# A change to a kernel

A Trainium2 kernel in raw Bass. Each change is traced through the code before it is run; then its result is given, and at the end why.

## The inputs

From the reference program:

~~~python
D_MODEL = 1024
BATCH = 1
SEQ = 512
DEPTH = 1
D_MIX = D_MODEL
D_LRU = D_MIX // 2
LRU_HEADS = 8
LRU_HEAD_DIM = D_LRU // LRU_HEADS
CONV_WIDTH = 4
LRU_C = 8.0
D_FOURIER = D_MIX - D_LRU
FOURIER_GROUPS = 4
FOURIER_GROUP_DIM = D_FOURIER // FOURIER_GROUPS
D_IN_PROJ = 2 * D_LRU + D_FOURIER
N_EXPERTS = 16
CAPACITY_FACTOR = 2
D_FF_EXPERT = 2 * D_MODEL
EPS = 1e-6
CHUNK = 64
LEFT_CHUNKS = 8
BAND_CHUNKS = LEFT_CHUNKS + 1
BAND = BAND_CHUNKS * CHUNK
N_HEADS = 8
HEAD_DIM = 64
ATTN_WIDTH = N_HEADS * HEAD_DIM
MAX_REL = 128
N_REL = CHUNK + MAX_REL
ATTN_SCALE = 1.0 / math.sqrt(HEAD_DIM)
NEG_INF = -1e30
SSM_WIDTH = 512
SSM_GROUP = 16
SSM_GROUPS = SSM_WIDTH // SSM_GROUP
SSM_STATE = 64
DT_MIN = 0.001
DT_MAX = 0.1
NORM_EPS = 1e-6
IN_COLS = 4 * ATTN_WIDTH + 2 * SSM_WIDTH + 2 * D_MODEL
SPLITS = list(np.cumsum([ATTN_WIDTH, ATTN_WIDTH, ATTN_WIDTH, ATTN_WIDTH, SSM_WIDTH, SSM_WIDTH, D_MODEL])[:])
_drawn_inputs = setup_inputs
def setup_inputs(seed=0):
    out = dict(first_inputs(seed))
    for name, value in second_inputs(seed + 1).items():
        if name != "x":
            out[name + "_2"] = value
    return out
def setup_inputs(seed=0):
    import zlib
    import numpy as np
    out = dict(_drawn_inputs(seed))
    spreads = {}
    factors = {'norm1_g': 3.136,
     'conv_b': 2.914,
     'lru_ba_f': 8.0,
     'lru_bx_f': 8.0,
     'lru_ba_b': 8.0,
     'lru_bx_b': 8.0,
     'norm2_g': 3.665,
     'normf_g': 2.712,
     'norm_gain_2': 8.0,
     'rel_bias_2': 8.0,
     'ssm_a_re_2': 64.0,
     'ssm_a_im_2': 64.0,
     'ssm_log_dt_2': 64.0,
     'ssm_b_re_2': 64.0,
     'ssm_b_im_2': 64.0,
     'ssm_c_re_2': 64.0,
     'ssm_c_im_2': 64.0,
     'b_glu_2': 53.947,
     'gate_bias_2': 40.359,
     'final_gain_2': 7.792}
    for name, (base, spread) in spreads.items():
        noise = np.random.default_rng([zlib.crc32(name.encode()), seed]).standard_normal(out[name].shape)
        drawn = base * np.exp(spread * noise) if base else spread * noise
        out[name] = __import__('jax').numpy.asarray(drawn.astype(out[name].dtype))
    for name, factor in factors.items():
        out[name] = (out[name] * factor).astype(out[name].dtype)
    return out
~~~

## The kernel

This version passes the check below. Parts that the changes do not touch are left out, as marked.

~~~python
from contextlib import ExitStack
import numpy as np
import concourse.bass as bass
from concourse import mybir
f32, f32r = mybir.dt.float32, mybir.dt.float32r
ALU = mybir.AluOpType
ACT = mybir.ActivationFunctionType
AX = mybir.AxisListType.X
P = 128
S = 512
D = 1024
TT = S // P
KT = D // P
LRU = D // 2
CT = LRU // P
CONV = 4
CONV_LEFT = CONV // 2
NE = 16
CAP = 2 * S // NE
# ... lines 20 to 29 left out
GRP, SG, NS = 32, 16, 64
T8 = P // SG
NCH = S // T8
# ... lines 33 to 41 left out
UNIT = 2048
RING = 12
RING2 = 3
B1_UNITS = 12
WIDE = 2 * UNIT
E_UNITS = 12
WIDE_RING = RING // 2
EARLY = 3
# ... lines 50 to 54 left out
TINY = -float(np.finfo(np.float32).tiny)
# ... lines 56 to 60 left out
COLS = [("g1", KT), ("g2", KT), ("gb2", KT), ("conv_w", CONV * CT), ("conv_b", CT),
# ... lines 62 to 75 left out
        self.bank_full, self.unit_used = bank_full, unit_used
# ... lines 77 to 94 left out
def build(nc, x, cols_d, cst_d, wbd_d, w_in, dft_s, earlier_d, w_out, w_gate, w_up, w_down, gf_d, w_in2, relp,
          bc_d, w_glu, w_ao, w_so, w_out2, gfin_d, out, u_dram, y_dram, x_dram, l_dram):
    with ExitStack() as ctx:
        base = (nc.sbuf_base + 31) // 32 * 32
        ends = {}
        def area(name, off, *shape, parts=P, dtype=f32):
            n = int(np.prod(shape))
            assert off >= 0 and off + n <= SBUF, (name, off + n)
            ends[name] = off + -(-n // 8) * 8
            v = nc.alloc_sbuf_tensor_at(name, [P, n], dtype, offset=base + 4 * off)[0:parts, :]
            if len(shape) == 1:
                return v
            letters = "abcd"[:len(shape)]
            return v.rearrange(f"p ({' '.join(letters)}) -> p {' '.join(letters)}",
                               **dict(zip(letters[1:], shape[1:])))
        def area_r(name, off, *shape):
            return area(name, off, *shape, dtype=f32r)
        def flat(v):
            return v.rearrange("p a b -> p (a b)")
        ring = [area(f"ring{s}", s * UNIT, UNIT) for s in range(RING)]
        ring_r = [area_r(f"ring{s}_r", s * UNIT, UNIT) for s in range(RING)]
        wide = [area(f"wide{s}", s * WIDE, WIDE) for s in range(WIDE_RING)]
        xres = area("xres", RING * UNIT, TT, D)
        nrm = area("nrm", ends["xres"], TT, D)
        hT = area("hT", ends["nrm"], KT, S)
        hT_hi = area_r("hT_hi", ends["nrm"], KT, S)
        hT_lo = area_r("hT_lo", ends["xres"], KT, S)
        added, turned_rows = nrm, xres
        hT_lo2 = area_r("hT_lo2", RING * UNIT, KT, S)
        extra = area("extra", ends["xres"], WIDE)
# ... lines 125 to 135 stand in the diff
        def col(name, i=0, n=1):
            return cols[:, COL[name] + i:COL[name] + i + n]
        mixT = area("mixT", Z, 2 * CT, S)
# ... lines 139 to 156 stand in the diff
        mid_lo = area_r("mid_lo", ends["mid_hi"], CT, P)
        aff = area("aff", Z, TT, NE + 2)
        posT = area("posT", ends["aff"], TT, NE + 2)
        sel = area("sel", ends["posT"], TT, CAP)
        gsel = area("gsel", ends["sel"], TT, 2, CAP)
        gselT = area("gselT", ends["gsel"], TT, P)
# ... lines 163 to 167 left out
        eo = area("eo", ends["actT"], 512)
# ... lines 169 to 173 left out
        slot_x2 = area("slot_x2", 11 * UNIT, 512)
        chosenT = area_r("chosenT", ends["gsel"], S)
        slot_hi, slot_lo = (area_r(n, ends["th"] + i * 512, 512) for i, n in enumerate(("slot_hi", "slot_lo")))
        lent = area("lent", ends["xinT"], WIDE)
# ... lines 178 to 189 stand in the diff
        zaT = area("zaT", 3 * UNIT, CT, S)
        zsT = area("zsT", 11 * UNIT, CT, S)
        gaT = area("gaT", 6 * UNIT, KT, S)
        assert ends["gaT"] <= RING * UNIT
        hi_b2 = [ring_r[s] for s in B2_HI]
        att_a = area("att_a", ends["xres"], 10 * P)
        att_b = area("att_b", ends["att_a"], 6 * P)
        att_c = area("att_c", 8 * UNIT, 4 * P)
# ... lines 198 to 216 left out
        hbd = area("hbd", ends["ybuf"], 2, CGP, 2, NCH)
        tmp = area("tmp", ends["hbd"], 2, 512)
        wext = area("wext", ends["tmp"], 2, CGP, P)
        wc = area("wc", ends["wext"], 2, CGP, (T8 + 1) * SG)
# ... lines 221 to 227 stand in the diff
        za_hi = area_r("za_hi", ends["pT"], CT, S)
        y_hi = area_r("y_hi", ends["za_hi"], CT, S)
        ga_hi = area_r("ga_hi", ends["pT"], KT, S)
        ys_hi = area_r("ys_hi", ends["bbd"], CT, S)
        za_lo, y_lo, ys_lo, ga_lo = (area_r(f"{n}_lo", ends[n] - w * S, w, S)
                                     for n, w in (("zaT", CT), ("qT", CT), ("kT", CT), ("gaT", KT)))
        assert ends["ga_hi"] <= ends["bbd"]
# ... lines 235 to 250 left out
        unit_used = sem("unit_used")
# ... lines 252 to 258 left out
        cols_in, cst_in, gf_in, rel_in = sem("cols_in"), sem("cst_in"), sem("gf_in"), sem("rel_in")
        bc_in, gfin_in = sem("bc_in"), sem("gfin_in")
        dve_step, act_step, pool_step = sem("dve_step"), sem("act_step"), sem("pool_step")
        square_sum, root_mean, normed = sem("square_sum"), sem("root_mean"), sem("normed")
        folded = sem("folded")
        pad_zero, halves, lam_ln, k_ready = (
            sem("pad_zero"), sem("halves"), sem("lam_ln"), sem("k_ready"))
        swap_in, decay_ready, gate_squared = sem("swap_in"), sem("decay_ready"), sem("gate_squared")
        conv_ready, acts_ready, m2_ready, root_ready, lru_done = (
            sem("conv_ready"), sem("acts_ready"), sem("m2_ready"), sem("root_ready"), sem("lru_done"))
        gelu_in, gelu_tanh, gt_free = sem("gelu_in"), sem("gelu_tanh"), sem("gt_free")
        soft_in, soft_out, aff_ready, pos_ready = (
            sem("soft_in"), sem("soft_out"), sem("aff_ready"), sem("pos_ready"))
        earlier_in, sel_ready, gsel_ready, tanh_ready, act_ready = (
            sem("earlier_in"), sem("sel_ready"), sem("gsel_ready"), sem("tanh_ready"), sem("act_ready"))
# ... lines 274 to 391 left out
        def read(name, ins):
            ins.then_inc(bank_read[jobs.bank(name)], 1)
# ... lines 394 to 414 left out
        split_tiles = [f"{n}{k}" for n, w in (("xT", KT), ("four", 2), ("mix", CT), ("lru", CT), ("yT", KT), ("za", CT), ("y", CT),
                                              ("ys", CT), ("ga", KT)) for k in (Y_ORDER if n == "yT" else range(w))]
# ... lines 417 to 425 left out
        def high_stands(eng, tile):
            eng.wait_ge(hi_ready, split_tiles.index(tile) + 1)
        def both_stand(eng, tile):
            if tile in jobs.of:
                was_read(eng, tile)
            else:
                eng.wait_ge(lo_ready, in_sbuf.index(tile) + 1)
# ... lines 433 to 448 left out
        def _(sp):
            def load(unit, src, inner):
                s = slot_of(unit)
                if unit >= MOE_END:
# ... lines 453 to 455 left out
                    sp.wait_ge(unit_used, last + 1)
                    if v == SLOT8_BACK:
                        sp.wait_ge(*jobs.end(f"pv{PAIRS - 1}"))
                sp.dma_start(view(unit, inner), src).then_inc(ring_full[s], 16)
            for t in range(TT):
                sp.dma_start(xres[:, t, :], x[t * P:(t + 1) * P, :]).then_inc(x_in[t], 16)
            w_in_k = w_in.rearrange("(k p) n -> p k n", p=P)
            top_rows, rest_rows = slice(0, KT // 2), slice(KT // 2, KT)
            sp.dma_start(view(0, 256)[:, top_rows, :], w_in_k[:, top_rows, 0:256]).then_inc(ring_full[0], 16)
            sp.dma_start(view(0, 256)[:, rest_rows, :], w_in_k[:, rest_rows, 0:256]).then_inc(rest_in, 16)
# ... lines 466 to 470 left out
            sp.dma_start(ring[W_DFT][:, 0:NDFT], dft_s).then_inc(ring_full[W_DFT], 16)
            w_out_m = w_out.rearrange("(m p) n -> p m n", p=P)
            load(8, w_out_m[:, 4:6, :], D)
            sp.wait_ge(unit_used, 5)
            load(9, w_out_m[:, 6:8, :], D)
            load(10, w_out_m[:, 0:2, :], D)
            def load_halves(e, m, dst, arrived, i):
                if m < KT:
                    w, j = (w_gate, w_up)[m % 2], m // 2
                    src = w[bass.ds(e, 1), 2 * j * P:(2 * j + 2) * P, :].rearrange("a (p i) n -> p (a i n)", i=2)
                else:
                    j = m - KT
                    src = w_down[bass.ds(e, 1), 4 * j * P:(4 * j + 4) * P, :].rearrange("a (p i) n -> p (a i n)", i=4)
                sp.wait_ge(half_used[i], 1)
                sp.dma_start(dst[:, 0:UNIT], src[:, 0:UNIT]).then_inc(half_full[i], 16)
                sp.wait_ge(unit_used, B1_UNITS + i + 1)
                sp.dma_start(dst[:, UNIT:WIDE], src[:, UNIT:WIDE]).then_inc(arrived, 16)
            def load_expert(e, m, dst, arrived, parts=False):
                if m < KT:
                    w, j = (w_gate, w_up)[m % 2], m // 2
                    src = w[bass.ds(e, 1), 2 * j * P:(2 * j + 2) * P, :].rearrange("a (p i) n -> p (a i n)", i=2)
                else:
                    j = m - KT
                    src = w_down[bass.ds(e, 1), 4 * j * P:(4 * j + 4) * P, :].rearrange("a (p i) n -> p (a i n)", i=4)
                    if parts and j == 2:
                        sp.dma_start(dst[:, 0:2 * D], src[:, 0:2 * D]).then_inc(down_rows[2], 16)
                        dst, src = dst[:, 2 * D:], src[:, 2 * D:]
                    elif parts:
                        sp.dma_start(dst[:, 0:2 * D], src[:, 0:2 * D]).then_inc(down_rows[0], 16)
                        sp.dma_start(dst[:, 2 * D:3 * D], src[:, 2 * D:3 * D]).then_inc(down_rows[1], 16)
                        dst, src = dst[:, 3 * D:], src[:, 3 * D:]
                sp.dma_start(dst, src).then_inc(arrived, 16)
            def load_first(n):
                q = place(n)
                load_expert(0, n, moe_ring[q], moe_full[q])
            sp.wait_ge(unit_used, 7)
            load_first(0)
            sp.wait_ge(unit_used, 8)
# ... lines 509 to 515 stand in the diff
            load_first(3)
            load_first(4)
            sp.wait_ge(unit_used, 11)
            load_first(6)
# ... lines 520 to 530 stand in the diff
                    for m in range(E_UNITS):
                        n = (r + 1) * E_UNITS + m
                        q = place(n)
                        if first and q == MOE_RING + 1:
                            load_halves(r + 1, m, moe_ring[1], moe_full[1], 1)
                            continue
                        if first:
                            sp.wait_ge(unit_used, B1_UNITS + before_in_ring[q - MOE_RING] + 1)
                        else:
                            sp.wait_ge(unit_used, i * (TURN * E_UNITS) + (B1_UNITS + n - MOE_RING + 1))
# ... lines 541 to 548 left out
            for u, c in enumerate(order):
# ... lines 550 to 554 left out
                if u == RING2 - 1:
                    for t in range(TT):
                        sp.wait_ge(between, t + 1)
                        sp.dma_start(x_dram[t * P:(t + 1) * P, :], added[:, t, :]).then_inc(x_saved, 16)
            sp.wait_ge(x_saved, 16 * TT)
            sp.wait_ge(slot_x2_out, 16)
            sp.wait_ge(*jobs.end(f"pv{PAIRS - 1}"))
            sp.dma_start(added, x_dram.rearrange("(t p) n -> p t n", p=P)).then_inc(x_back, 16)
# ... lines 563 to 567 left out
            for o in range(2 * TT):
                t, h = o // 2, slice(o % 2 * 512, o % 2 * 512 + 512)
                sp.wait_ge(final_ready, o + 1)
                sp.dma_start(out[t * P:(t + 1) * P, h], added[:, t, h]).then_inc(stored, 16)
            sp.wait_ge(stored, 16 * 2 * TT)
        @block.tensor
        def _(pe):
# ... lines 575 to 780 left out
            def expert(e, turn, r, final=False):
# ... lines 782 to 844 left out
                for j in range(4):
                    parts, two = final and j == 3, final and j == 2
# ... lines 847 to 1039 left out
        def _(act_e):
            steps = [0]
            def link(ins):
                steps[0] += 1
# ... lines 1044 to 1049 stand in the diff
                for t in range(TT):
                    act_e.wait_ge(x_in[t], 16)
                    act_e.activation(nrm[:, t, :], xres[:, t, :], ACT.Square, scale=D ** -0.5,
# ... lines 1053 to 1060 stand in the diff
                    tile_hi(hT_hi[:, k, :], bank[k][:, :], scale=col(gain, k))
            def copy_out(name, dst, src=None):
                full(act_e, name)
                read(name, act_e.activation(dst, bank[jobs.bank(name)][:, :] if src is None else src, ACT.Copy))
            def weights_hi(unit):
                loaded(act_e, unit)
                if unit == 9:
                    act_e.wait_ge(unit_used, 6)
# ... lines 1069 to 1075 stand in the diff
                    s = B2_HI[unit - M]
                    act_e.wait_ge(unit_used, last_of[s // 2] + 1)
                elif unit > M:
                    act_e.wait_ge(unit_used, unit - 1)
                act_e.activation(hi_of(unit), used(unit, ring[slot_of(unit)]), ACT.Copy).then_inc(w_hi, 1)
# ... lines 1081 to 1089 stand in the diff
            link(act_e.activation(kneg, kneg, ACT.Exp, scale=-1.0))
            act_e.activation(kneg, kneg, ACT.Ln, bias=1.0).then_inc(lam_ln, 1)
            act_e.wait_ge(pad_zero, 1)
            def project_out(n):
                copy_out(f"in{n}", lrux[:, n, CONV_LEFT:CONV_LEFT + S] if n < CT else mixT[:, n if n < 8 else n - 8, :])
            def gates(c):
                if c == 0:
                    act_e.wait_ge(k_ready, 1)
                for d in range(2):
                    tile = gt[:, d, :, :]
                    if c:
                        act_e.wait_ge(gt_free, c)
                    for j in range(2):
# ... lines 1103 to 1109 stand in the diff
                                     bias=kpos[:, k:k + 1])
                    act_e.activation(tile[:, 3, :], tile[:, 0, :], ACT.Tanh, scale=kneg[:, k:k + 1],
                                     bias=kneg[:, k:k + 1]).then_inc(decay_ready, 1)
                    act_e.wait_ge(decay_ready, 2 * c + d + 1)
                    act_e.activation(tile[:, 0, :], tile[:, 2, :], ACT.Square).then_inc(acts_ready, 1)
            def roots_of(c):
                for d in range(2):
                    act_e.wait_ge(m2_ready, 2 * c + d + 1)
                    act_e.activation(gt[:, d, 3, :], gt[:, d, 3, :], ACT.Sqrt).then_inc(root_ready, 1)
# ... lines 1119 to 1123 left out
            def gelu_tanhs(c):
                act_e.wait_ge(gelu_in, c + 1)
                act_e.activation(lrux[:, c, 0:S], lrux[:, c, 0:S], ACT.Tanh, scale=GELU_C * GELU_A).then_inc(gelu_tanh, 1)
            def gate_out(c):
# ... lines 1128 to 1130 left out
                act_e.activation(lrux[:, c, 0:S], mixT[:, c, :], ACT.Square).then_inc(gate_squared, 1)
# ... lines 1132 to 1174 left out
            for c in range(CT):
                act_e.wait_ge(lru_done, c + 1)
                tile_hi(mix_hi[c], mixT[:, c, :])
            weights_hi(11)
            for t in range(TT):
# ... lines 1180 to 1187 left out
                if t:
                    act_e.wait_ge(square_sum, TT + t)
                else:
                    act_e.wait_ge(lru_done, CT)
                act_e.activation(squares, xres[:, t, :], ACT.Square,
# ... lines 1193 to 1198 stand in the diff
            copy_out("scoreT", score, bank[jobs.bank("scoreT")][0:NE, :])
            act_e.wait_ge(bank_full[0], moe_told[0] - 1)
            act_e.activation(first_rows, bank[0][:, :], ACT.Copy).then_inc(bank_read[0], 1)
            full(act_e, "posT")
            read("posT", act_e.activation(posT[:, :, 0:NE], bank[jobs.bank("posT")][:, 0:TT * NE].rearrange("p (t e) -> p t e", t=TT),
                                          ACT.Copy))
            def expert(e, final=False):
# ... lines 1206 to 1220 left out
                act_e.wait_ge(unit_used, e * E_UNITS + (B1_UNITS + KT - 1))
                for b in range(2):
                    act_e.activation(th[:, b, :], bank[1 + b][:, :], ACT.Tanh, scale=0.5).then_inc(tanh_ready, 1)
# ... lines 1224 to 1232 left out
                if not final:
                    act_e.wait_ge(unit_used, e * E_UNITS + (B1_UNITS + E_UNITS))
                    act_e.activation(eo, bank[7][:, :], ACT.Copy).then_inc(bank_read[7], 1)
# ... lines 1236 to 1242 left out
            act_e.wait_ge(unit_used, last_of[B2_HI[0] // 2] + 1)
            act_e.activation(hi_of(M)[:, 0:UNIT // 2], ring[slot_of(M)][:, 0:UNIT // 2], ACT.Copy)
            act_e.wait_ge(slot_root, 1)
            act_e.activation(slot_hi, th[:, 0, :], ACT.Copy, scale=stat[:, 50:51]).then_inc(slot_high, 1)
            act_e.activation(hi_of(M)[:, UNIT // 2:UNIT], ring[slot_of(M)][:, UNIT // 2:UNIT], ACT.Copy).then_inc(w_hi, 1)
# ... lines 1248 to 1250 left out
            act_e.activation(prep[:, 0, :], col("log_dt", 0, GP), ACT.Exp).then_inc(prep_exp, 1)
            act_e.wait_ge(prep_in, 2)
            act_e.activation(prep[:, 3, :], prep[:, 1, :], ACT.Exp).then_inc(prep_exp, 1)
            act_e.activation(prep[:, 4, :], prep[:, 1, :], ACT.Exp, scale=float(T8)).then_inc(prep_exp, 1)
            act_e.wait_ge(sin_arg, 1)
            act_e.activation(prep[:, 7, :], prep[:, 5, :], ACT.Sin, scale=0.5).then_inc(prep_sin, 1)
# ... lines 1257 to 1277 left out
            for i in range(STEPS):
# ... lines 1279 to 1290 left out
                for n in range(2):
                    name, g = f"gate{2 * i + n}", 2 * i + n
                    full(act_e, name)
                    src = bank[jobs.bank(name)][:, :]
                    if g < 2 * CT:
                        dst = (zaT if g < CT else zsT)[:, g % CT, :]
                        if g == CT:
                            act_e.wait_ge(slot_x2_out, 16)
                        act_e.activation(dst, src, ACT.Tanh, scale=0.5).then_inc(th_ready, 1)
                    else:
                        j = g - 2 * CT
# ... lines 1302 to 1308 stand in the diff
                        for h in (i - 1, i):
                            name = f"probT{h}_{b}"
                            copy_out(name, pTs[h % 2][:, at:at + w], bank[jobs.bank(name)][:, 0:w])
                if i % 2 == 0 and 0 < i < HEADS:
# ... lines 1313 to 1323 left out
                if i in (GELU_STEP, GELU_STEP + 1):
                    cs = range(2 * (i - GELU_STEP), 2 * (i - GELU_STEP) + 2)
                    for c in cs:
                        act_e.wait_ge(ygelu_in, c + 1)
                        act_e.activation(tmp[:, c % 2, :], tmp[:, c % 2, :], ACT.Tanh, scale=GELU_C).then_inc(ytanh, 1)
# ... lines 1329 to 1332 left out
            weights_hi(M + 22)
            for n in range(CT):
                name = f"glu{n}"
                if n == 0:
# ... lines 1337 to 1343 stand in the diff
                tile_hi(ys_hi[:, c, :], ysT[:, c, :])
            for u in range(24, 27):
                weights_hi(M + u)
            for d in range(KT):
# ... lines 1348 to 1352 left out
            for o in range(2 * TT):
                was_read(act_e, f"fin{o}")
                h = slice(o % 2 * 512, o % 2 * 512 + 512)
                act_e.activation(turned_rows[:, o // 2, h], added[:, o // 2, h], ACT.Square, scale=D ** -0.5,
                                 accum_out=stat[:, 40 + o:41 + o]).then_inc(square_sum, 1)
                if o % 2:
                    t = o // 2
                    act_e.wait_ge(half_sum, t + 1)
                    act_e.wait_ge(square_sum, 2 * TT + o + 1)
                    act_e.activation(stat[:, 52 + t:53 + t], stat[:, 40 + o:41 + o], ACT.Sqrt,
                                     bias=stat[:, 48 + t:49 + t]).then_inc(deviation, 1)
        @block.gpsimd
        def _(pool):
            steps = [0]
            def link(ins):
                steps[0] += 1
                ins.then_inc(pool_step, 1)
                pool.wait_ge(pool_step, steps[0])
            def roots(n0, count0):
                for t in range(TT):
                    pool.wait_ge(square_sum, count0 + t + 1)
# ... lines 1374 to 1377 left out
            pool.memset(lrux, 0.0).then_inc(pad_zero, 1)
            link(pool.memset(stat[:, 62:63], -0.5))
            def swap(c):
                pool.wait_ge(conv_ready, c + 1)
                if c:
                    full(pool, f"lru{c - 1}_3")
                for a in range(2):
# ... lines 1385 to 1392 stand in the diff
            for t in range(TT):
                c, g = stat[:, 28 + t:29 + t], stat[:, 36 + t:37 + t]
                pool.wait_ge(x_sums, t + 1)
                link(pool.tensor_scalar(c, stat[:, 24 + t:25 + t], 1.0, EPS, ALU.mult, ALU.add))
# ... lines 1397 to 1415 left out
            pool.indirect_dma_start(x_dram.rearrange("t (a c) -> (t a) c", a=2),
                                    bass.IndirectOffsetOnAxis(ap=slot_row, axis=0), slot_x2, None).then_inc(slot_x2_out, 16)
# ... lines 1418 to 1474 left out
            for t in range(TT):
                c = stat[:, 48 + t:49 + t]
                pool.wait_ge(square_sum, 2 * TT + 2 * t + 1)
                pool.tensor_scalar(c, stat[:, 40 + 2 * t:41 + 2 * t], 1.0, EPS, ALU.mult, ALU.add).then_inc(half_sum, 1)
        @block.vector
        def _(dve):
            steps = [0]
            def link(ins):
                steps[0] += 1
                ins.then_inc(dve_step, 1)
                dve.wait_ge(dve_step, steps[0])
            def tt(out_, a, b, op):
                return dve.tensor_tensor(out_, a, b, op)
# ... lines 1488 to 1498 left out
            def tile_lo(tile, dst, src, hi):
                high_stands(dve, tile)
                tt(dst, src, hi, ALU.subtract).then_inc(lo_ready, 1)
            def scaled_lo(prefix, gain, ks, low):
                for k in ks:
                    if prefix == "xT" and k >= 3 * KT // 4:
                        full(dve, f"{prefix}{KT - 1}")
                    high_stands(dve, f"{prefix}{k}")
# ... lines 1507 to 1519 stand in the diff
            dve.wait_ge(rest_high, 1)
# ... lines 1521 to 1528 stand in the diff
            link(dve.tensor_scalar(kpos, col("lam", 0, 2 * CT), 0.0, None, ALU.min))
            link(tt(kpos, kpos, kneg, ALU.subtract))
            link(dve.tensor_scalar(kpos, kpos, LRU_C / 2, None, ALU.mult))
            dve.tensor_scalar(kneg, kpos, -1.0, None, ALU.mult).then_inc(k_ready, 1)
            def convolved(c):
                was_read(dve, f"in{c}")
                o = conv[:, c, :]
                link(dve.tensor_scalar(o, lrux[:, c, 0:S], col("conv_w", c), col("conv_b", c), ALU.mult, ALU.add))
# ... lines 1537 to 1541 left out
            def recurrence_inputs(c):
                for d in range(2):
                    dve.wait_ge(acts_ready, 2 * c + d + 1)
                    stt(gt[:, d, 3, :], gt[:, d, 0, :], 1.0, gt[:, d, 3, :], ALU.add, ALU.mult).then_inc(m2_ready, 1)
# ... lines 1546 to 1548 left out
            def recurrence_scans(c):
# ... lines 1550 to 1556 left out
                tt(conv[:, c, :], gt[:, 0, 0, :], gt[:, 1, 0, :], ALU.add).then_inc(gt_free, 1)
# ... lines 1558 to 1573 left out
            def gated_lru(c):
                dve.wait_ge(gelu_tanh, c + 1)
                link(stt(mixT[:, c, :], lrux[:, c, 0:S], 1.0, mixT[:, c, :], ALU.add, ALU.mult))
                stt(mixT[:, c, :], mixT[:, c, :], 0.5, conv[:, c, :], ALU.mult, ALU.mult).then_inc(lru_done, 1)
            def gelu_cubes():
                for c in range(CT):
                    dve.wait_ge(gate_squared, c + 1)
                    g = lrux[:, c, 0:S]
                    stt(g, g, 1.0 / GELU_A, mixT[:, c, :], ALU.add, ALU.mult).then_inc(gelu_in, 1)
# ... lines 1583 to 1668 left out
            def gated(e):
                return tt(gsel, sel.unsqueeze(2).to_broadcast([P, TT, 2, CAP]),
                          aff[:, :, bass.ds(e, 1)].unsqueeze(3).to_broadcast([P, TT, 2, CAP]), ALU.mult)
# ... lines 1672 to 1680 left out
            dve.wait_ge(earlier_in, 16)
            full(dve, "row0")
            for t in range(TT):
                last = dve.scalar_tensor_tensor(counted, bank[jobs.bank("row0")][:, :], aff[:, t, 0:1],
                                                earlier[:, (TT - 1 - t) * P:(TT - 1 - t) * P + S], ALU.subtract, ALU.is_gt,
                                                accum_out=stat[:, 24 + t:25 + t])
                if t < TT - 1:
                    link(last)
            read("row0", last)
            was_read(dve, "row0")
# ... lines 1691 to 1697 stand in the diff
            gathered()
            top_scores(range(2, CAP // 8))
# ... lines 1700 to 1705 stand in the diff
            def slot_products(e, factor=0.5):
                for b in range(2):
                    dve.wait_ge(tanh_ready, 2 * e + (b + 1))
                    stt(th[:, b, :], th[:, b, :], 1.0, bank[1 + b][:, :], ALU.add, ALU.mult).then_inc(bank_read[1 + b], 1)
                dve.wait_ge(unit_used, e * E_UNITS + (B1_UNITS + KT))
# ... lines 1711 to 1713 left out
            def expert(e, plain=False, first=False):
# ... lines 1715 to 1718 left out
                dve.wait_ge(sel_ready, e + 2)
                if plain:
                    dve.tensor_copy(gsel, sel.unsqueeze(2).to_broadcast([P, TT, 2, CAP])).then_inc(gsel_ready, 1)
                else:
                    gated(e + 1).then_inc(gsel_ready, 1)
                filled(0, 0)
                if not plain:
                    dve.wait_ge(gsel_ready, e + 2)
                    select(e + 2).then_inc(sel_ready, 1)
# ... lines 1728 to 1746 left out
            for t in range(TT):
                for b in SCATTER[2 * t:2 * t + 2]:
                    dve.wait_ge(bank_read[b], LAST * EU[b] + moe_uses[b])
                tt(turned_rows[:, t, :], added[:, t, :], gfb, ALU.mult).then_inc(gained, 1)
# ... lines 1751 to 1755 left out
            for t in range(TT):
                dve.wait_ge(x_root, t + 1)
                stt(added[:, t, :], added[:, t, :], stat[:, 28 + t:29 + t], gfb, ALU.mult, ALU.mult).then_inc(between, 1)
# ... lines 1759 to 1943 left out
            def scores_out(p, a):
                h = 2 * p + a
                for q in range(TT):
                    b, at = SCORE_AT[a, q]
                    name, nk, dst = f"score{p}_{b}", (q + 1) * P, att_tile(a, q)
                    full(dve, name)
                    src = bank[jobs.bank(name)][:, at:at + nk]
# ... lines 1951 to 1965 left out
            for i in range(STEPS):
# ... lines 1967 to 1983 left out
                for n in range(2):
                    g = 2 * i + n
                    if g < 2 * CT:
                        name = f"gate{g}"
                        dst = (zaT if g < CT else zsT)[:, g % CT, :]
# ... lines 1989 to 2021 left out
                read(name, dve.tensor_scalar(tmp[:, 0, :], bank[jobs.bank(name)][:, :], 0.5, col("b_glu", c),
                                             ALU.mult, ALU.add))
# ... lines 2024 to 2070 left out
def lay_out(i):
# ... lines 2072 to 2082 left out
    parts = {
        "g1": tiles(f["norm1_g"]), "g2": tiles(f["norm2_g"]), "gb2": tiles(f["norm_gain_2"][0]),
        "conv_w": tiles(f["conv_w"].reshape(-1)), "conv_b": tiles(f["conv_b"]),
        "bias_lru": np.concatenate([tiles(f[n]) for n in ("lru_ba_f", "lru_bx_f", "lru_ba_b", "lru_bx_b")], 1),
        "lam": np.concatenate([tiles(f["lru_lam_f"]), tiles(f["lru_lam_b"])], 1),
        "b_glu": tiles(f["b_glu_2"][0]), "gate_b": tiles(f["gate_bias_2"][0]),
# ... lines 2089 to 2096 left out
    cols = np.concatenate([parts[n] for n, _ in COLS], 1).astype(np.float32)
# ... lines 2098 to 2112 left out
    earlier = np.where(np.arange(S + (TT - 1) * P) <= (TT - 1) * P + np.arange(P)[:, None], TINY, 0.0).astype(np.float32)
# ... lines 2114 to 2121 left out
def kernel(**inputs):
# ... lines 2123 to 2126 left out
    for name, a in lay_out(inputs).items():
        a = np.ascontiguousarray(a)
        arrays[f"in_{name}"] = a
        args.append(nc.dram_tensor(f"in_{name}", a.shape, mybir.dt.from_np(a.dtype), kind="ExternalInput").ap())
    args.append(nc.dram_tensor("out", (S, D), f32, kind="ExternalOutput").ap())
    args.append(nc.dram_tensor("u_scratch", (LRU, T8, NCH), f32, kind="Internal").ap())
    args.append(nc.dram_tensor("y_scratch", (LRU, T8, NCH), f32, kind="Internal").ap())
    args.append(nc.dram_tensor("x_scratch", (S, D), f32, kind="Internal").ap())
    args.append(nc.dram_tensor("l_scratch", (CT, P, (2 * T8 - 1) * SG), f32, kind="Internal").ap())
# ... lines 2136 to 2138 left out
~~~

## The check

Each version is built for the chip and then run in the instruction-level simulator with its race detector on. The run must end, and the outputs must be finite and agree with the reference within bounds. A version can fail by a data race, a semaphore race, a deadlock, NaN or inf, wrong values, a read of memory that it has not written, or a refusal by the build. The simulator fills memory that was never written with NaN and refuses most reads of bytes that still belong to an earlier tile. The race detector takes semaphore waits and drains, with what follows from them, as order. Queue order serves between TensorE's matmuls and transposes, except in the row-tile case below; on another engine it does not order a compute instruction's write after an earlier compute instruction's read, whatever the distance. It also counts as data races, when nothing orders them, two engines on one PSUM bank and 32-partition quadrant, reads included; two matmuls from different row tiles of one tiling mode into one bank and quadrant; and two Pool instructions in which different Q7 cores both read or both write the same 16 partitions, the cores being counted from each operand's start partition. A wait on an engine's compute instruction covers its earlier compute instructions. Most reads of SBUF or PSUM bytes last written under another tensor's name are refused, padding included.

## Change 1, to the kernel above

~~~diff
--- before.py
+++ after.py
@@ -125,11 +125,9 @@
         cols = area("cols", ends["hT"], NCOLS)
         cst = area("cst", ends["cols"], NCST)
         stat = area("stat", ends["cst"], 64)
-        hbias = area("hbias", ends["stat"], 4 * CT + 3 * KT)
-        kpos = area("kpos", ends["hbias"], 2 * CT)
-        kneg = area("kneg", ends["kpos"], 2 * CT)
+        hbias = area("hbias", ends["stat"], 3 * KT)
         eps = stat[:, 63:64]
-        slot_row = area("slot_row", ends["kneg"], 1, dtype=mybir.dt.uint32)
+        slot_row = area("slot_row", ends["hbias"], 1, dtype=mybir.dt.uint32)
         Z = ends["slot_row"]
         ident, dft, slotrow = cst[:, 0:P], cst[:, P:3 * P], cst[:, 3 * P:3 * P + CAP]
         group_of = cst[:, 3 * P + CAP:NCST]
@@ -139,18 +137,24 @@
         lrux = area("lrux", ends["mixT"], CT, S + CONV)
         conv = area("conv", ends["lrux"], CT, S)
         gt = area("gt", ends["conv"], 2, 4, S)
-        ring.append(area("ring12", ends["conv"], UNIT))
-        ring_r.append(area_r("ring12_r", ends["conv"], UNIT))
-        hi_b1 = [ring_r[9], ring_r[5], ring_r[11], area_r("hi_out", ends["conv"] + UNIT, UNIT)]
-        squares = area("squares", ends["lrux"], D)
-        earlier = area("earlier", ends["squares"], S + (TT - 1) * P)
-        assert ends["earlier"] <= ends["conv"]
+        xT = [area("xT_a", ends["mixT"], KT // 2, S), area("xT_b", ends["mixT"] + KT // 2 * S, KT // 2, S)]
+        ring.append(area("ring12", ends["xT_b"], UNIT))
+        ring_r.append(area_r("ring12_r", ends["xT_b"], UNIT))
+        last_early = area("early1", ends["ring12"], WIDE)
+        squares = area("squares", ends["early1"], D)
+        earlier = area("earlier", ends["early1"], S + (TT - 1) * P)
+        top = area("top", ends["earlier"], 8, parts=NE)
+        gfb = area("gfb", ends["early1"], D)
+        hi_b1 = [ring_r[9], ring_r[5], ring_r[11], area_r("hi_out", ends["nrm"] + CT * S, UNIT)]
         mix_hi = [hT_hi[:, g, :] for g in range(CT)] + [area_r(f"mix_hi{g}", 3 * UNIT + g * S, S) for g in range(CT)]
         mix_lo = area_r("mix_lo", Z, 2 * CT, S)
         hi_dft = area_r("hi_dft", ends["gt"], NDFT)
         fold = area("fold", ends["hi_dft"], CT, HALF)
         sin_part = area("sin_part", ends["hi_dft"], CT, HB)
         swapped = area("swapped", max(ends["fold"], ends["sin_part"]), S)
+        gate_bias = area("gate_bias", ends["swapped"], 4 * CT)
+        kpos = area("kpos", ends["gate_bias"], 2 * CT)
+        kneg = area("kneg", ends["kpos"], 2 * CT)
         four_hi = area_r("four_hi", 0, 2, 2, CT, P)
         four_lo = area_r("four_lo", ends["four_hi"], 2, 2, CT, P)
         mid_hi = area_r("mid_hi", ends["four_lo"], CT, P)
@@ -178,12 +182,10 @@
         assert ends["lent"] == ends["eo"]
         first_rows = area("first_rows", ends["gsel"], 512)
         early = [area(f"early{EARLY - 1}", ends["nrm"], WIDE)]
-        late = [area(f"early{i}", ends["eo"] + i * WIDE, WIDE) for i in range(EARLY - 1)]
-        early += late[::-1]
-        score = area("score", ends[f"early{EARLY - 2}"], S, parts=NE)
-        rank = area("rank", ends["score"], S, parts=NE)
-        top = area("top", ends["rank"], 8, parts=NE)
-        xT = [area("xT_a", ends["mixT"], KT // 2, S), area("xT_b", ends["gt"], KT // 2, S)]
+        early += [last_early, area("early0", ends["eo"], WIDE)]
+        assert ends["early0"] <= ends["ring12"]
+        score = area("score", ends["sel"], S, parts=NE)
+        rank = area("rank", ends["gsel"], S, parts=NE)
         qT = area("qT", 0 * UNIT, CT, S)
         kT = area("kT", 1 * UNIT, CT, S)
         v_s = area("v_s", 2 * UNIT, TT, LRU)
@@ -221,7 +223,6 @@
         st = area("st", ends["wc"], 2, CGP, P)
         toep = area("toep", ends["st"], CG, P)
         gsT = area("gsT", ends["tmp"], KT, S)
-        gfb = area("gfb", ends[f"early{EARLY - 2}"], D)
         prep = area("prep", ends["wext"], 24, GP)
         prot = area("prot", ends["prep"], 2, GP, NCH // 2)
         assert ends["gsT"] <= ends["toep"] and ends["prot"] <= ends["toep"]
@@ -509,7 +510,10 @@
             load_first(1)
             load_expert(0, EXTRA, extra, extra_full)
             sp.wait_ge(gt_free, CT)
+            high_stands(sp, f"lru{CT - 1}")
+            both_stand(sp, f"lru{CT - 1}")
             load(11, w_out_m[:, 2:4, :], D)
+            load_first(8)
             sp.wait_ge(unit_used, 9)
             load_first(2)
             sp.wait_ge(unit_used, 10)
@@ -520,11 +524,9 @@
             sp.wait_ge(unit_used, B1_UNITS)
             load_first(7)
             sp.wait_ge(*jobs.end("logitT"))
-            load_first(8)
+            load_first(9)
             sp.wait_ge(*jobs.end("logits"))
             load_expert(0, LENT, lent, lent_full)
-            sp.wait_ge(sel_ready, 1)
-            load_first(9)
             load_halves(0, E_UNITS - 1, moe_ring[0], moe_full[0], 0)
             def load_turn(i, first=False, final=False):
                 for r in range(TURN):
@@ -1044,6 +1046,7 @@
                 ins.then_inc(act_step, 1)
                 act_e.wait_ge(act_step, steps[0])
             act_e.dma_start(cst, cst_d).then_inc(cst_in, 16)
+            act_e.dma_start(cols, cols_d).then_inc(cols_in, 16)
             def deviations():
                 act_e.wait_ge(eps_set, 1)
                 act_e.activation(stat[:, 61:62], eps, ACT.Sqrt)
@@ -1053,8 +1056,6 @@
                                      accum_out=stat[:, t:t + 1]).then_inc(square_sum, 1)
                     act_e.wait_ge(square_sum, t + 1)
                     act_e.activation(stat[:, 4 + t:5 + t], stat[:, t:t + 1], ACT.Sqrt, bias=eps).then_inc(deviation, 1)
-                    if t == 0:
-                        act_e.dma_start(cols, cols_d).then_inc(cols_in, 16)
             def scaled_hi(prefix, gain, order=range(KT)):
                 for k in order:
                     full(act_e, f"{prefix}{k}")
@@ -1069,7 +1070,7 @@
                 elif unit == 10:
                     act_e.wait_ge(unit_used, 8)
                 elif unit == 11:
-                    act_e.wait_ge(gt_free, CT)
+                    act_e.wait_ge(unit_used, 8)
                 elif unit in in_units[2:]:
                     act_e.wait_ge(unit_used, in_units[in_units.index(unit) - 2] + 1)
                 elif unit in (M, M + 1):
@@ -1081,9 +1082,9 @@
             def tile_hi(dst, src, **kw):
                 act_e.activation(dst, src, ACT.Copy, **kw).then_inc(hi_ready, 1)
             deviations()
-            act_e.wait_ge(cols_in, 16)
             loaded(act_e, 0)
             act_e.activation(hi_of(0)[:, 0:UNIT // 2], ring[0][:, 0:UNIT // 2], ACT.Copy).then_inc(w_hi, 1)
+            act_e.wait_ge(cols_in, 16)
             scaled_hi("xT", "g1")
             weights_hi(1)
             act_e.wait_ge(halves, 1)
@@ -1103,7 +1104,7 @@
                         name = f"lru{c}_{2 * d + j}"
                         full(act_e, name)
                         read(name, act_e.activation(tile[:, j, :], bank[jobs.bank(name)][:, :], ACT.Tanh, scale=0.5,
-                                                    bias=hbias[:, (2 * d + j) * CT + c:(2 * d + j) * CT + c + 1]))
+                                                    bias=gate_bias[:, (2 * d + j) * CT + c:(2 * d + j) * CT + c + 1]))
                     was_read(act_e, f"lru{c}_{2 * d}")
                     k = CT * d + c
                     act_e.activation(tile[:, 2, :], tile[:, 0, :], ACT.Exp, scale=kpos[:, k:k + 1],
@@ -1193,6 +1194,8 @@
                                  accum_out=stat[:, 8 + t:9 + t]).then_inc(square_sum, 1)
                 if t < TT - 1:
                     turned_out((0, 1))
+            act_e.wait_ge(square_sum, 2 * TT)
+            act_e.dma_start(earlier, earlier_d).then_inc(earlier_in, 16)
             copy_out("logitT", logT, bank[jobs.bank("logitT")][:, 0:P])
             act_e.wait_ge(soft_in, 1)
             act_e.activation(aff[:, :, 0:NE], aff[:, :, 0:NE], ACT.Exp).then_inc(soft_out, 1)
@@ -1302,7 +1305,7 @@
                         dst = (gaT if j < KT else gsT)[:, j % KT, :]
                         if j == KT:
                             full(act_e, f"ssm{CT - 1}")
-                        read(name, act_e.activation(dst, src, ACT.Tanh, scale=0.5, bias=hbias[:, 24 + j:25 + j]))
+                        read(name, act_e.activation(dst, src, ACT.Tanh, scale=0.5, bias=hbias[:, KT + j:KT + 1 + j]))
                 if i % 2 == 1 and i < HEADS:
                     for b in range(3):
                         w, at = (4, 3, 3)[b] * P, (0, 4, 7)[b] * P
@@ -1337,7 +1340,7 @@
                     full(act_e, f"score{PAIRS - 1}_1")
                 full(act_e, name)
                 read(name, act_e.activation(ysT[:, n, :], bank[jobs.bank(name)][:, :], ACT.Tanh, scale=0.25,
-                                            bias=hbias[:, 16 + CT + n:17 + CT + n]))
+                                            bias=hbias[:, CT + n:CT + 1 + n]))
             weights_hi(M + 23)
             for c in range(CT):
                 act_e.wait_ge(glu_ready, c + 1)
@@ -1385,8 +1388,6 @@
                     pool.dma_start(swapped[64 - 64 * a:128 - 64 * a, :], conv[64 * a:64 * a + 64, c, :]).then_inc(swap_in, 16)
             for c in range(CT):
                 swap(c)
-            pool.wait_ge(lru_done, CT)
-            pool.dma_start(earlier, earlier_d).then_inc(earlier_in, 16)
             roots(8, TT)
             pool.wait_ge(unit_used, B1_UNITS + WIDE_RING + EARLY)
             pool.dma_start(gfb, gf_d.partition_broadcast(P)).then_inc(gf_in, 16)
@@ -1507,13 +1508,12 @@
                     read(f"{prefix}{k}", stt(low[:, k, :], bank[k][:, :], col(gain, k), hT_hi[:, k, :], ALU.mult,
                                              ALU.subtract))
             for t in range(TT):
-                if t == TT - 1:
-                    dve.wait_ge(cols_in, 16)
-                    link(dve.tensor_scalar(kneg, col("lam", 0, 2 * CT), -1.0, None, ALU.mult))
-                    tt(kneg, kneg, col("lam", 0, 2 * CT), ALU.max).then_inc(halves, 1)
                 dve.wait_ge(deviation, t + 1)
                 link(dve.reciprocal(stat[:, 4 + t:5 + t], stat[:, 4 + t:5 + t]))
                 dve.tensor_scalar(nrm[:, t, :], xres[:, t, :], stat[:, 4 + t:5 + t], None, ALU.mult).then_inc(normed, 1)
+            dve.wait_ge(cols_in, 16)
+            link(dve.tensor_scalar(kneg, col("lam", 0, 2 * CT), -1.0, None, ALU.mult))
+            tt(kneg, kneg, col("lam", 0, 2 * CT), ALU.max).then_inc(halves, 1)
             scaled_lo("xT", "g1", range(2), hT_lo)
             dve.wait_ge(rest_in, 16)
             dve.tensor_copy(hi_of(0)[:, UNIT // 2:UNIT], ring[0][:, UNIT // 2:UNIT]).then_inc(rest_high, 1)
@@ -1521,8 +1521,8 @@
             weights_lo(0)
             scaled_lo("xT", "g1", range(2, KT), hT_lo)
             weights_lo(1)
-            dve.tensor_scalar(hbias[:, 0:4 * CT], col("bias_lru", 0, 4 * CT), 0.5, None, ALU.mult)
-            dve.tensor_scalar(hbias[:, 4 * CT:4 * CT + 3 * KT], col("b_glu", 0, 3 * KT), 0.5, None, ALU.mult)
+            dve.tensor_scalar(gate_bias, col("bias_lru", 0, 4 * CT), 0.5, None, ALU.mult)
+            dve.tensor_scalar(hbias, col("b_glu", 0, 3 * KT), 0.5, None, ALU.mult)
             wr = col("w_router", 0, KT * 2 * NE).rearrange("p (k e) -> p k e", k=KT)
             tt(wr, wr, col("g2", 0, KT).unsqueeze(2).to_broadcast([P, KT, 2 * NE]), ALU.mult)
             dve.wait_ge(lam_ln, 1)
@@ -1691,7 +1691,6 @@
             tt(sel, stat[:, 24:28].unsqueeze(2).to_broadcast([P, TT, CAP]),
                slotrow.unsqueeze(1).to_broadcast([P, TT, CAP]), ALU.is_equal).then_inc(sel_ready, 1)
             dve.wait_ge(sel_ready, 1)
-            gated(0).then_inc(gsel_ready, 1)
             was_read(dve, "scoreT")
             top_scores(range(2))
             dve.wait_ge(bank_full[0], moe_told[0])
@@ -1700,6 +1699,8 @@
             link(dve.tensor_scalar(score, score, -0.5, None, ALU.is_lt))
             link(dve.tensor_tensor_scan(rank, ones[0:NE, :].to_broadcast([NE, S]), score, 0.0, ALU.mult, ALU.add))
             tt(rank, rank, score, ALU.mult).then_inc(pos_ready, 1)
+            dve.wait_ge(pos_ready, 1)
+            gated(0).then_inc(gsel_ready, 1)
             was_read(dve, "posT")
             dve.wait_ge(gsel_ready, 1)
             select(1).then_inc(sel_ready, 1)
~~~

### Trace

1. Hunks in order.
 - `hbias` shrinks from 40 to 24 columns. `kpos`/`kneg` leave the permanent area, and `slot_row` and `Z` move down.
 - `xT_b` moves from `ends["gt"]` to `mixT + 2048`. `ring12` moves to `ends["xT_b"]`, and `last_early` ("early1"), `squares`, `earlier`, `top` and `gfb` follow it. `hi_out` goes to `ends["nrm"] + CT*S`. `gate_bias`, `kpos`, `kneg` go after `swapped`.
 - `score` goes to `ends["sel"]` and `rank` to `ends["gsel"]`; `early0` goes at `ends["eo"]`.
 - SP: two waits before `load(11)`, `load_first(8)` and `load_first(9)` earlier, `sel_ready` wait removed.
 - ACT: `cols` DMA first; unit 11 waits `unit_used >= 8`; `cols_in` wait later; bias indices; `earlier` DMA moved here from Pool.
 - DVE: `halves` after the norm loop; `gate_bias` written; `gated(0)` after `pos_ready`.

2. Bias indices. The old `hbias[:, 24+j]` was 16 + 8 + j; now `KT + j` = 8 + j, with 16 columns removed. The old 16+CT+n is now CT+n. `hbias` holds 3*KT = 24 columns, and j runs to 15, so the last slice is 23:24. These agree.

3. Layout in words from Z. `mixT` is 2*CT*S = 4096, `lrux` 4*516 = 2064, `conv` 2048, `gt` 4096. So `lrux` is Z+4096..6160, `conv` 6160..8208, `gt` 8208..12304. `xT_a` is Z..Z+2048, `xT_b` 2048..4096. `ring12` is Z+4096..6144, inside `lrux`. `early1` is 6144..10240, over the end of `lrux`, `conv` and half of `gt`. `squares` is 10240..11264 and `earlier` 10240..11136 (896 words), both in `gt`. `top` is 11136..11144 and `gfb` 10240..11264.

4. Does `squares` overlapping `earlier` race? `squares` is written by ACT in the four Square instructions. ACT then runs `act_e.wait_ge(square_sum, 2 * TT)` = 8, which covers four plus four increments, and then starts the `earlier` DMA. That write-after-write is closed. `squares` is written from `gt` space after `lru_done >= CT`; `lru_done` of c=3 follows the reads of `gt` by the scans and the sum `conv` on DVE in program order, and a wait on a later DVE instruction covers earlier ones. Closed.

5. `top` overlaps the tail of `squares` (squares 10240..11264, top 11136..11144 on 16 partitions). `top` is first written by DVE in `top_scores`, after `was_read(dve, "scoreT")`. ACT's scoreT copy follows the squares on ACT, and its increment covers them. Closed. `gfb` overlaps both `earlier` and `top`; Pool loads it after `unit_used >= B1_UNITS + WIDE_RING + EARLY` = 21. PE's expert 0 work depends on gsel and sel(0), which follow DVE's last read of `earlier`. For `top`, PE needs `posT`, built from `rank`, before expert 1; but does `unit_used` 21 arrive inside expert 0? Expert 0 needs `gsel_ready >= 1`, now issued after `pos_ready`, hence after `top_scores`. That closes the new overlap.

6. `score` at `ends["sel"]` is the space of `gsel` (TT*2*CAP = 4*2*64 = 512 words), and S = 512. `rank` at `ends["gsel"]` is the space of `gselT` (512), and `first_rows` starts there too. Does ACT write `first_rows` while `rank` is live? ACT: `act_e.wait_ge(bank_full[0], moe_told[0] - 1)`, then `activation(first_rows, bank[0], Copy)`, placed before `full(act_e, "posT")`. `rank` is transposed by PE into posT. The activation into `first_rows` depends on `bank_full[0]`, a matmul count whose PE instructions are not printed. DVE also waits `bank_full[0], moe_told[0]` in the middle of its top-score work, before `rank` is written. If the bank-0 product comes before posT on PE, ACT writes `first_rows` (S*4 bytes on 128 partitions) unordered with DVE's scan into `rank`.

7. Is any order present? DVE's `dve.wait_ge(bank_full[0], moe_told[0])` is followed by `gathered()` and `top_scores(range(2, CAP // 8))`, then `link(score ...)` and `link(tensor_tensor_scan(rank ...))`. `bank_full[0]` reaching `moe_told[0]` is one group past `moe_told[0] - 1`, and that last group must reuse bank 0 after `bank_read[0]`, which ACT's `first_rows` copy increments. PE reuses the bank only after the read, so DVE's wait covers ACT's write. What reads `first_rows`? PE's bank-0 group that brings `bank_full[0]` to `moe_told[0]` likely does, and DVE waits for that count before `top_scores(range(2, CAP // 8))` and before `rank` is written. So the read precedes the scan through DVE's wait on `bank_full[0]`. Closed.

8. `score` versus `gsel`: `gated(0)` writes `gsel` after `dve.wait_ge(pos_ready, 1)`, which covers DVE's reads of `score`. ACT's `copy_out("scoreT", score)` is before it through `was_read`. PE's transpose reads `rank` only, in `gselT` space; `gselT` is written after gsel and after PE's transpose of `gsel`. Its writer fills `gselT` after PE transposes; `was_read(dve,"posT")` stands on DVE before `select(1)`. If ACT or DVE writes `gselT` before PE has read `rank`, a race would arise, but PE's order of posT and the gsel transposes is omitted; ACT copies posT before calling `expert`, so an ACT copy is ordered.

9. But does PE wait on `gsel_ready` before issuing posT? In the old code gsel preceded rank. If PE transposes `gsel` first and then the posT of `rank`, there is no cycle, because DVE's `gated(0)` needs only `pos_ready`, a DVE increment. But does the bank-0 group at `moe_told[0]` need `gsel`? It works on the rows gathered with `sel` by the group before it, so it needs `sel_ready >= 1` and ACT's `first_rows` copy but not `gsel`; the gate weight enters on scatter. No cycle shows.

10. `kneg`, `kpos`, `gate_bias` after `swapped`. `early0` at `ends["eo"]` must end by `ring12` = Z+4096 by assert. `xinT` and the others below are unchanged in offset, so Z + … + eo ≤ Z, hmm: `ends["eo"] + 4096 ≤ ends["ring12"]` = Z+6144 requires `ends["eo"] ≤ Z+2048`. That only fits if step 3 is rechecked: `xT` is declared from `ends["mixT"]`, not from Z. `lent` alone is 4096 words below `ends["eo"]`, so step 3's base was wrong.

11. Corrected offsets: `ends["mixT"]` = Z+4096. `xT_a` is Z+4096..6144, `xT_b` 6144..8192, `ring12` 8192..10240, `early1` 10240..14336. `squares`, `earlier` and `gfb` start at 14336, `top` at 15232. The `early0` assert becomes `ends["eo"]` ≤ Z+6144, which is feasible. The relative overlaps of steps 4 and 5 stay as argued. `squares` may now lie over `fold`, `swapped` or `gate_bias`, whose last uses precede `lru_done` = 4.

12. `conv` runs Z+6160..8208, because `lrux` carries 4*4 = 16 padding words. `ring12` starts at Z+8192. They share 16 words: `conv[:, 3, 496:512]`. Previously `ring12` began at `ends["conv"]`, with no overlap. Who uses slot 12? The slot function is omitted, but `load(11, ...)` stands behind `sp.wait_ge(gt_free, CT)`, the wait for `gt` space where `ring12` lay, and `ring_r[11]` is a high half. Unit 11 is therefore the load that lands in `ring12`.

13. Last trip, c=3. DVE executes `tt(conv[:, c, :], gt[:, 0, 0, :], gt[:, 1, 0, :], ALU.add).then_inc(gt_free, 1)`, giving `gt_free` = 4. Later `gated_lru(3)` reads `conv[:, 3, :]` in `stt(mixT..., 0.5, conv[:, c, :], ...)` and increments `lru_done` to 4. SP waits for `gt_free` = 4, `high_stands(lru3)` and `both_stand(lru3)`. The last two concern the splits of the convolution result that fed the gate matmuls, which are earlier than the scan. None waits on `lru_done`. The DMA into `ring12` writes 64 bytes per partition that DVE may still have to read.

14. Could a printed wait close it? `load(11)` has `unit_used` waits only for a later ring branch, and PE's units before 11 do not depend on `gated_lru(3)` in any printed line. The added waits guard the old `conv` contents, not the new sum.

15. Others: `load_first(8)` to `early1` lies in the second half of `gt` and above, with reads of `gt` done at `gt_free` = 4. The `cols` DMA on ACT moves earlier, with `cols_in` waited before `scaled_hi`, and DVE waits before reading `lam`; closed. `hi_out` in `hT` beyond the first four tiles, with `unit_used >= 8`, depends on omitted PE order.

16. The forecast is a data race: the unit 11 load into `ring12` against DVE's read of the last 16 columns of `conv[:, 3, :]`. It exists whatever the timing, since no printed wait orders the two. If the DMA landed first, values would also be wrong, but the race detector meets it first. The remaining doubt is the unseen slot map.

Verdict before the run: it fails with a data race (chance of passing: 17 in 100).

### Result

The version passed the check. It also gave the right result on a Trainium2 chip.

## Why change 1 passed

A near version failed with a data race:

~~~text
RaceCondition: Single-core race (core 0)
WRITE(xT_b_143) without proper synchronization with prior op READ(ring12_r_98) which is PE instruction #609, but this WRITE is only synchronized with PE instructions through #608.
Prior Instruction I-1411 :  PE Matmult out=[dt.float32@bank5_set:[[512, 128], [1, 512]]] in=[dt.float32r@ring12_r_98_set:[[2048, 128], [1, 512]], dt.float32r@hT_hi_82_set+1280:[[4096, 128], [1, 128]]] start_tensor_calc=False stop_tensor_calc=False tile_size=(128, 128) tile_position=(0, 0) 
[cut]
~~~

From that version to this one (the hunks that bear on the fault; 9 others are left out):

~~~diff
--- before.py
+++ after.py
@@ -140,9 +138,13 @@
         conv = area("conv", ends["lrux"], CT, S)
         gt = area("gt", ends["conv"], 2, 4, S)
-        last_slot = ends["conv"] - 48
-        ring.append(area("ring12", last_slot, UNIT))
-        ring_r.append(area_r("ring12_r", last_slot, UNIT))
+        xT = [area("xT_a", ends["mixT"], KT // 2, S), area("xT_b", ends["mixT"] + KT // 2 * S, KT // 2, S)]
+        ring.append(area("ring12", ends["xT_b"], UNIT))
+        ring_r.append(area_r("ring12_r", ends["xT_b"], UNIT))
+        last_early = area("early1", ends["ring12"], WIDE)
+        squares = area("squares", ends["early1"], D)
+        earlier = area("earlier", ends["early1"], S + (TT - 1) * P)
+        top = area("top", ends["earlier"], 8, parts=NE)
+        gfb = area("gfb", ends["early1"], D)
         hi_b1 = [ring_r[9], ring_r[5], ring_r[11], area_r("hi_out", ends["nrm"] + CT * S, UNIT)]
-        squares = area("squares", ends["lrux"], D)
         mix_hi = [hT_hi[:, g, :] for g in range(CT)] + [area_r(f"mix_hi{g}", 3 * UNIT + g * S, S) for g in range(CT)]
         mix_lo = area_r("mix_lo", Z, 2 * CT, S)
@@ -178,12 +183,8 @@
         first_rows = area("first_rows", ends["gsel"], 512)
         early = [area(f"early{EARLY - 1}", ends["nrm"], WIDE)]
-        late = [area("early0", ends["eo"], WIDE), area("early1", ends["ring12"], WIDE)]
+        early += [last_early, area("early0", ends["eo"], WIDE)]
         assert ends["early0"] <= ends["ring12"]
-        early += late[::-1]
-        earlier = area("earlier", ends["early1"], S + (TT - 1) * P)
-        top = area("top", ends["earlier"], 8, parts=NE)
         score = area("score", ends["sel"], S, parts=NE)
         rank = area("rank", ends["gsel"], S, parts=NE)
-        xT = [area("xT_a", ends["mixT"], KT // 2, S), area("xT_b", last_slot, KT // 2, S)]
         qT = area("qT", 0 * UNIT, CT, S)
         kT = area("kT", 1 * UNIT, CT, S)
~~~

The tightest new overlap is `ring12` on the tail of `conv`. In words from `Z`, `conv` is 6160 to 8208 and `ring12` is 8192 to 10240, so they share 16 words: `conv[:, 3, 496:512]`. `gt_free` = 4 alone would not protect them, because `gated_lru(3)` reads `conv` after that increment.

The added `high_stands(sp, f"lru{CT - 1}")` closes it. In `split_tiles` the `lru` names are the gated outputs. Their high parts are made by `act_e.wait_ge(lru_done, c + 1)` and `tile_hi(mix_hi[c], mixT[:, c, :])`. With 8 `xT`, 4 `four`, 1 `mid`, 4 `mix` and 4 `lru` tiles, SP waits for `hi_ready` = 21. That lies behind `lru_done` = 4 and so behind the read of `conv`.

The near version put both `ring12` and `xT_b` at `last_slot`, `ends["conv"] - 48`, which is 8160 to 10208. PE #609 reads `ring12_r` as an output-projection weight, likely unit 11 with `mix_hi[2]`. The write of `xT_b` was ordered only through #608. Now `xT_b` is 6144 to 8192 and ends exactly where `ring12` begins. In the kernel before the change they were also apart, at `ends["gt"]` and `ends["conv"]`. The deciding rule, that an overwrite must be ordered after the read, is in the check and the message.

The trace in hindsight. The forecast was wrong. Step 12 found the 16 shared words correctly. Step 13 then said that the two `lru3` waits "concern the splits of the convolution result" and that "None waits on `lru_done`", and step 14 that they guard the old `conv` contents. The meaning of the tile name was assumed.

The printed `split_tiles` puts `lru` after `mix` and before `yT`. The printed ACT loop that waits `lru_done` and calls `tile_hi(mix_hi[c], mixT[:, c, :])` stands just before the work on the turned rows. That matches the `lru` names to the gated outputs and carries SP past `gated_lru(3)`. The second fault ranked in step 16, wrong values, falls with it.

Step 1 put `xT_b` at `mixT + 2048`, where the code has `ends["mixT"]` plus 2048; so step 3's offsets for the new areas were too low, and step 11 corrected them. Step 4 then still stood on `squares` lying in `gt`; it begins at 14336, past the end of `gt` at 12304. Step 15 treated only the reads of `gt` for `early1`, which runs from 10240 to 14336 and so also covers `hi_dft` from 12304 on. No step visited the pair that the near version broke, `xT_b` against `ring12`.

To carry over. When a moved buffer overlaps another and the change adds waits on named tiles, trace each name to the instruction that increments its semaphore, and to what that instruction waited for, before calling the overlap unordered. Compare the moved areas with each other as well as with the old ones.
